# A change to a kernel

A Trainium2 kernel in raw Bass. Each change is traced through the code before it is run; then its result is given, and at the end why.

## The inputs

From the reference program:

~~~python
D_MODEL = 2048
BATCH = 1
SEQ = 256
DEPTH = 2
HEAD_DIM = 128
MIX_WIDTH = 2048
Q_BLOCK = 128
ROPE_THETA = 10000.0
EPS = 1e-6
MASKED = -1e30
FORCED = 1e9
NSA_HEADS = 8
NSA_KV_GROUPS = 2
NSA_CMP_LEN = 32
NSA_CMP_STRIDE = 16
NSA_CMP_HIDDEN = 256
NSA_SEL_LEN = 64
NSA_SEL_TOPN = 16
NSA_WINDOW = 512
DIFF_HEADS = 4
DIFF_QK_DIM = 64
DIFF_V_DIM = 128
DSA_HEADS = 12
DSA_KV_HEADS = 4
IDX_HEADS = 16
IDX_DIM = 64
DSA_TOPK_MAX = 256
MEM_HEADS = 4
MEM_LEN = 256
EVEN_SPLITS = (
    NSA_HEADS * HEAD_DIM,
    6 * NSA_KV_GROUPS * HEAD_DIM,
    NSA_HEADS * 3,
    NSA_HEADS * HEAD_DIM,
    DIFF_HEADS * 2 * DIFF_QK_DIM,
    DIFF_HEADS * 2 * DIFF_QK_DIM,
    DIFF_HEADS * DIFF_V_DIM,
    DIFF_HEADS * DIFF_V_DIM,
    MEM_HEADS * HEAD_DIM,
    MEM_HEADS * HEAD_DIM,
)
EVEN_IN = sum(EVEN_SPLITS)
ODD_IN = sum(ODD_SPLITS)
DEPTH_2 = 1
POOL_WIDTH = 1024
POOL_WINDOWS = (2, 4, 8, 16)
POOL_GROUPS = len(POOL_WINDOWS)
POOL_GROUP = POOL_WIDTH // POOL_GROUPS
def setup_inputs(seed=0):
    out = dict(first_inputs(seed))
    for name, value in second_inputs(seed + 1).items():
        if name != "x":
            out[name + "_2"] = value
    return out
def setup_inputs(seed=0):
    import zlib
    import numpy as np
    out = dict(_drawn_inputs(seed))
    spreads = {}
    factors = {'norm_gain': 3.049,
     'mem_norm_gain': 8.0,
     'mem_qk_gain': 8.0,
     'nsa_qk_gain': 8.0,
     'diff_qk_gain': 5.539,
     'diff_lambda': 7.103,
     'diff_subln_gain': 6.381,
     'dsa_qk_gain': 8.0,
     'g_mix_2': 4.806,
     'g_cross_2': 8.0,
     'g_mem_2': 8.0,
     'g_ffn_2': 64.0,
     'g_final_2': 7.839}
    for name, (base, spread) in spreads.items():
        noise = np.random.default_rng([zlib.crc32(name.encode()), seed]).standard_normal(out[name].shape)
        drawn = base * np.exp(spread * noise) if base else spread * noise
        out[name] = __import__('jax').numpy.asarray(drawn.astype(out[name].dtype))
    for name, factor in factors.items():
        out[name] = (out[name] * factor).astype(out[name].dtype)
    return out
~~~

## The kernel

This version passes the check below. Parts that the changes do not touch are left out, as marked.

~~~python
import math
from contextlib import ExitStack
import concourse.bass as bass
from concourse import mybir
import numpy as np
F32 = mybir.dt.float32
F32R = mybir.dt.float32r
BF16 = mybir.dt.bfloat16
I32 = mybir.dt.int32
U32 = mybir.dt.uint32
ALU = mybir.AluOpType
ACT = mybir.ActivationFunctionType
AX = mybir.AxisListType.X
P = 128
D = 2048
S = 256
NT = S // P
KC = D // P
DH = 128
EPS = 1e-6
# ... lines 21 to 26 stand in the diff
E1 = 128
EA_KV, EA_G, EA_Z, EB, EM, EVEN_IN = 1024, 2560, 2584, 3608, 5656, 6680
OI, OZ, OM, ODD_IN = 2560, 3664, 5200, 6224
def tables():
    f = np.float32
    out = {}
    out["ident"] = np.eye(P, dtype=f)
    t = np.arange(S)
    def rot(pos, half, theta):
        inv = (f(theta) ** (-np.arange(half, dtype=f) / f(half))).astype(f)
        ang = pos.astype(f)[:, None] * inv[None, :]
        c, s = np.cos(ang), np.sin(ang)
        return np.concatenate([c, c, -s, s], axis=1).astype(f)
# ... lines 40 to 68 left out
class Item:
    def __init__(self, src, shape):
        self.src, self.shape = src, shape
        self.size = int(np.prod(shape))
def build(nc, A, out):
    with ExitStack() as ctx:
        build_in(nc, A, out, ctx)
def build_in(nc, A, out, ctx):
    def sb(name, shape, dt=F32):
        return ctx.enter_context(nc.sbuf_tensor(name, shape, dt))
    def sem(name):
        return ctx.enter_context(nc.semaphore(name))
    ps = ctx.enter_context(nc.psum_tensor("ps", [P, 8, 512], F32))
    sb("to_2048", [P, 480])
# ... lines 83 to 91 stand in the diff
    work = sb("work", [P, WORK])
    ident = sb("ident", [P, P])
    identb = sb("identb", [P, P], BF16)
    causal = sb("causal", [P, NT, S], BF16)
    mask2 = sb("mask2", [P, NT, S], BF16)
    gains = sb("gains", [P, 7, KC])
    small = sb("small", [P, 256])
    def W(off, *shape):
        n = int(np.prod(shape))
        assert off + n <= WORK, (off, shape)
        v = work[:, off:off + n]
        if len(shape) == 2:
            v = v.rearrange("p (a b) -> p a b", a=shape[0])
# ... lines 105 to 108 left out
    hi_done = sem("hi_done")
    lo_done = sem("lo_done")
    item_used = sem("item_used")
    evac_act = sem("evac_act")
    evac_dve = sem("evac_dve")
# ... lines 114 to 116 left out
    norm_r = sem("norm_r")
# ... lines 118 to 190 left out
    class Gemm:
        def __init__(self, w, c0, c1, dst, step=COLS, order=(0, 1, 2, 3)):
# ... lines 193 to 196 left out
            self.act0, self.dve0 = evacs[-1]
            self.adds = dst is None
            for c in range(c0, c1, step):
# ... lines 200 to 202 left out
                for j in order if c == c0 else range(4):
                    at = 4 * KC // 4 * P * c + j * P * 4 * n
                    items.append(Item(w[at:at + P * 4 * n].rearrange("(p x) -> p x", p=P), (4, n)))
    class OutGemm:
        def __init__(self, w, parts, columns):
            self.first, self.parts = len(items) // 4, parts
            self.act0, self.dve0 = evacs[-1]
            self.steps = [[(j, c, j == part[0], j == part[-1]) for c in cols for j in part]
                          for part, cols in zip(parts, columns)]
            for j, c, _, _ in self.steps[0] + self.steps[1]:
                at = 4 * KC // 4 * P * COLS * c + j * P * 4 * COLS
                items.append(Item(w[at:at + P * 4 * COLS].rearrange("(p x) -> p x", p=P), (4, COLS)))
# ... lines 215 to 217 left out
    Y = W(0, NT, D)
# ... lines 219 to 223 left out
    B_PROJ = W(4096, NT, 2048)
    BQT, BKT = W(8192, 8, S), W(10240, 4, S)
    A_PROJ = W(11520, NT, 3608)
# ... lines 227 to 232 left out
    C_PROJ = W(4096, NT, 5200)
# ... lines 234 to 238 left out
    g_memkv = [None, None]
    g_m = [None, None]
    g_out = [None, None]
    g_memkv[0] = Gemm(part("mem_w_kv", 0), 0, 1024, ("split2", MKV, MV[0]))
    g_memkv[1] = Gemm(part("mem_w_kv", 1), 0, 1024, ("split2", MKV1, MV1))
    g_m[0] = Gemm(part("even_w", EM), 0, EVEN_IN - EM, M_PROJ)
    g_akv = Gemm(part("even_w", EA_KV), 0, EA_G - EA_KV, A_PROJ[:, :, EA_KV:EA_G])
    g_b = Gemm(part("even_w", EB), 0, EM - EB, B_PROJ)
# ... lines 247 to 250 left out
    for j in range(2):
        for q in range(4):
            items.append(Item(A["cmp_w1"][j, q], (8, CMP_HID)))
    g_gz = Gemm(part("even_w", EA_G), 0, EB - EA_G, A_PROJ[:, :, EA_G:EB], STEP_GZ)
    g_out[0] = OutGemm(part("w_out", 0), ((2, 3), (0, 1)), ((0, 1, 2, 3), (2, 3, 0, 1)))
    g_m[1] = Gemm(part("odd_w", OM), 0, ODD_IN - OM, M_PROJ, order=(2, 3, 0, 1))
    g_ci = Gemm(part("odd_w", OI), 0, OZ - OI, C_PROJ[:, :, OI:OZ], STEP_CI)
    g_c = Gemm(part("odd_w", 0), 0, OI, C_PROJ)
    g_cz = Gemm(part("odd_w", OZ), 0, OM - OZ, C_PROJ[:, :, OZ:OM])
# ... lines 260 to 314 left out
    def row_turn(src, gain, quarters=(0, 1, 2, 3), shift=0):
        blocks = []
        for k in [4 * q + e for q in quarters for e in (0, 2)]:
            blocks.append(([src[:, t, (k + i - shift) * P:(k + i - shift + 1) * P] for i in range(2) for t in range(NT)],
                           [(hT_hi[:, k + i], hT_lo[:, k + i], (i * S, (i + 1) * S),
# ... lines 320 to 364 left out
    plan["raw"] = head_turn(heads_of(A_PROJ, EA_KV, 4), RAWT)
# ... lines 366 to 384 left out
    ROPE_C = W(23952, 256)
    VIS = W(24208, NT, 16)
    CH = W(23440, 2, CMP_HID)
# ... lines 388 to 464 left out
    PQT = W(0, KC, S)
# ... lines 466 to 485 left out
    gsm = sb("gsm", [P, 4, P])
    LAM = W(11264, 4, 64)
    GFIN = W(16384, D)
    XG = W(4096, NT, 1024)
    posi = sb("posi", [P, NT], I32)
    inv2 = sb("inv2", [P, 16])
    block = ctx.enter_context(nc.Block())
    @block.sync
    def _(sp):
        for c, landing in ((0, mem_half), (D // 2, mem_in)):
            for t in range(NT):
                sp.dma_start(Y[:, t, c:c + D // 2], A["mem"][t * P:(t + 1) * P, c:c + D // 2]).then_inc(landing, 16)
        for n in range(n_static):
            it = items[n]
            if n == 0:
                sp.wait_ge(mem_half, 32)
# ... lines 502 to 508 stand in the diff
                for t in range(NT):
                    sp.dma_start(x[:, t], A["x"][0, t * P:(t + 1) * P]).then_inc(x_in, 16)
        uu = A["w_u_t"]
        vv = A["w_v_2"][0].rearrange("(r c) d -> c r d", c=E1)
        for n, (what, q) in enumerate(order):
# ... lines 514 to 520 stand in the diff
            sp.wait_ge(dve_out, t + 1)
            sp.dma_start(out[0, t * P:(t + 1) * P, 1024:2048], x[:, t, 1024:2048]).then_inc(out_done, 16)
    AT_MK_ROOTS, AT_MK_HEADS, AT_MK_TURN = 2, 3, 5
    AT_MEM_ROOTS, AT_MEM_HEADS, AT_MEM_TURN, AT_MEM = 2, 3, 4, 6
    AT_RAW, AT_K, AT_K_ROOTS, AT_K_HEADS = 13, 17, 19, 20
    AT_B_SQUARES, AT_B_ROOTS, AT_B_HEADS, AT_B_TURN, AT_B, AT_BLK = 24, 26, 27, 31, 35, 36
    AT_AQ, AT_AQ_ROOTS, AT_AQ_HEADS = 40, 42, 43
    AT_CH, AT_SUB, AT_SUB_ROOTS, AT_SUB_HEADS, AT_KCN, AT_ROWS = 47, 48, 49, 50, 49, 52
    AT_CMP, AT_CMP_ROOTS, AT_CMP_HEADS, AT_KCT, AT_GATES, AT_QK = 51, 52, 53, 56, 58, 57
    AT_DQ_TURN, AT_DILATED = 1, 5
    AT_C_SILU = 44
    AT_ANGLES, AT_POOL, AT_POOLED, AT_DQ, AT_DK = 6, 10, 14, 18, 26
    AT_ROPE, AT_TURN, AT_SCORES, AT_SQUARES, AT_C_KEYS, AT_ROOTS, AT_HEADS = 13, 17, 21, 26, 30, 36, 37
    class Steps:
# ... lines 535 to 551 left out
        def begin(self, g):
            self.slot, self.base = -1, g if isinstance(g, int) else 4 * g.first
# ... lines 554 to 574 left out
        def side(self, program, n):
            if program is not None:
                self.slot = n - self.base
# ... lines 578 to 583 left out
    def _(pe):
# ... lines 585 to 606 left out
            next(steps)
            turns[name][1] += 1
        def gemm(g, side=None, turned=None, turning=None):
            n_full = sum(w == g.step for w in g.widths)
            def group(i, q, width, turned=None, turning=None, order=(0, 1, 2, 3)):
                par = (g.first + q) % 2
                for j in range(4):
                    if turned:
                        pe.wait_ge(turn_dve, turn_counts[plan[turned].first + 2 * j + 2][1])
                    pe.wait_ge(lo_done, 4 * i + (4 * g.first + j + 1))
                    n = 4 * g.first + j
                    for k in range(4):
                        c = 4 * order[j] + k
# ... lines 620 to 627 stand in the diff
                    mm.then_inc(item_used, 1)
                    if turned and j == 0:
                        turn_pair(turned)
                    if turning and j in turning[1]:
                        turn_pair(turning[0])
                    if side is not None:
                        st.side(side, 4 * (g.first + i) + j)
            def emptied(i):
                if not isinstance(i, int) or g.dve0 + i - 1 > 0:
                    if not g.adds:
                        pe.wait_ge(evac_act, i + (g.act0 - 1))
                    pe.wait_ge(evac_dve, i + (g.dve0 - 1))
            pairs = n_full // 2 if n_full >= 4 and side is None and not turned and not turning else 0
# ... lines 641 to 655 left out
        def out_part(g, p, rows=None, ahead=0, turning=None, side=None):
            first, sum0, steps = g.part(p)
            for _ in range(ahead):
                turn_pair(rows)
            n_sum = sum0
            for m, (j, c, begins, ends) in enumerate(steps):
                n = first + m
                if begins:
                    pe.wait_ge(evac_act, g.act0 - (n_sum == 0))
                    pe.wait_ge(evac_dve, g.dve0 + n_sum - 1)
                if rows:
                    pe.wait_ge(turn_dve, turn_counts[plan[rows].first + 2 * g.parts[p].index(j) + 2][1])
                if g is g_out2 and p == 0:
                    pe.wait_ge(mix_lo, 4 * j + 4)
                pe.wait_ge(lo_done, n + 1)
                for k in range(4):
# ... lines 672 to 678 stand in the diff
                mm.then_inc(item_used, 1)
                n_sum += ends
                if ahead and m == 0 and len(g.parts[p]) > ahead:
                    turn_pair(rows)
                if turning and m in turning[1]:
                    turn_pair(turning[0])
                st.side(side, n)
        def turn(T):
            for _ in turn_steps(T):
                pass
        def turn_steps(T):
            for b, (srcs, outs) in enumerate(T.blocks):
                n = T.first + b
# ... lines 692 to 771 left out
        def cross_side():
            yield
            pe.wait_ge(evac_act, g_xk.act0 + 1)
# ... lines 775 to 783 left out
        def attended(T):
            pe.wait_ge(o_used, T.first + len(T.units))
        def qk_phases():
            for _ in range(3):
                st.meet()
        def cmp_gemm(side):
            for j in range(2):
                pe.wait_ge(evac_act, cmp_act0 - 1 + j)
                pe.wait_ge(evac_dve, cmp_dve0 - 1 + j)
                for q in range(4):
                    n = 4 * cmp_first + 4 * j + q
                    pe.wait_ge(lo_done, n + 1)
                    pe.wait_ge(blk_lo, 4 * j + q + 1)
# ... lines 797 to 804 stand in the diff
                        mm = pe.matmul(o, lo, wh, start=False, stop=last)
                    mm.then_inc(item_used, 1)
                    st.side(side, n)
        def first_side():
            yield from memory_side(0)
            yield from st.until(AT_RAW)
            pe.wait_ge(evac_act, g_akv.act0 + 1)
            pe.wait_ge(evac_dve, g_akv.dve0 + 1)
            attended(plan["am0"])
            yield from turn_steps(plan["raw"])
            yield from st.until(AT_B_TURN + 1)
            st.take()
            yield from turn_steps(plan["bq"])
# ... lines 818 to 823 left out
            pe.wait_ge(evac_act, cmp_act0 + 2)
# ... lines 825 to 908 left out
        gemm(g_memkv[0], turned="mem0")
        gemm(g_memkv[1], turning=("x0", (0, 1, 2)))
        side = keys_side()
        st.begin(g_m[0])
        gemm(g_m[0], side, turned="x0")
        st.rest(side)
        side = first_side()
        st.begin(g_akv)
        gemm(g_akv, side)
        gemm(g_b, side)
        gemm(g_aq, side)
        cmp_gemm(side)
        gemm(g_gz, side, turning=("y0a", (2, 3)))
# ... lines 922 to 928 left out
        gemm(g_m[1], turned="x1")
# ... lines 930 to 933 left out
        gemm(g_cz, side, turning=("y1a", (3,)))
# ... lines 935 to 966 left out
        st.meet()
        turn(plan["xq"])
        st.meet()
        attend(plan["ax"])
        st.meet()
        turn(plan["y3"])
        st.meet()
        for j in range(4):
            n = 4 * co_first + j
            pe.wait_ge(lo_done, n + 1)
            for t in range(NT):
                o = ps[:, 2 * (j % 2) + t, :]
                if j >= 2 and t == 0:
# ... lines 980 to 986 stand in the diff
            mm.then_inc(item_used, 1)
        def scaled_pair(q):
            pe.wait_ge(rows_act, q + 1)
            pe.wait_ge(rows_dve, q + 1)
            turn_pair("x4")
        pe.wait_ge(evac_dve, co_dve0 + 4)
        scaled_pair(0)
        scaled_pair(1)
        def key_scores(g):
            if g == 0:
                turned(plan["sk"])
            pe.wait_ge(evac_act, pq_act0 + g + 1)
            pe.wait_ge(evac_dve, pq_dve0 + g + 1)
# ... lines 1000 to 1008 left out
        for g in range(4):
            if g >= 2:
                pe.wait_ge(evac_act, pq_act0 + g - 1)
                pe.wait_ge(evac_dve, pq_dve0 + g - 1)
            for j in range(4):
                n = 4 * (pq_first + g) + j
                pe.wait_ge(lo_done, n + 1)
                if g == 0:
                    pe.wait_ge(turn_dve, turn_counts[plan["x4"].first + 2 * j + 2][1])
                for k in range(4):
                    for c in range(4):
                        o = ps[:, 2 * (g % 2) + c // 2, (c % 2) * S:(c % 2 + 1) * S]
                        a = k * 512 + c * P
# ... lines 1022 to 1032 stand in the diff
                    scaled_pair(j + 2)
                if g == 0 and j == 2:
                    turn(plan["sk"])
                if j == 2 and g > 0:
                    key_scores(g - 1)
        key_scores(3)
        st.meet()
        def activations(i, s, q):
            pe.wait_ge(lo_done, 4 * i + (u_first[q] + s + 1))
            if q > 0:
# ... lines 1043 to 1060 stand in the diff
            mm.then_inc(item_used, 1)
        def dense(i, s):
            n = s + 1
            b = s % 2
            pe.wait_ge(rows_ready, 4 * i + n)
            pe.wait_ge(hot_ready, 4 * i + n)
            pe.wait_ge(kept, 4 * i + n)
            for k in range(TG):
                o = ps[:, 2 + 2 * b + k // 4, (k % 4) * E1:(k % 4 + 1) * E1]
                for n in range(3):
                    mm = pe.matmul(o, hot_r[:, b, k // 2, :, k % 2], hot_g[:, b, k // 2, n, :, k % 2],
                                   start=n == 0, stop=n == 2)
            mm.then_inc(gate_ready, 1)
        def outputs(i, s, q, first, last):
            pe.wait_ge(lo_done, 4 * i + (v_first[q] + s + 1))
            pe.wait_ge(c_lo_done, 4 * i + (c_first[q] + s + 1))
            fresh = range(8) if q == 0 else range(2) if q <= LASTU else ()
            ends = range(2) if q < LASTU else range(8) if q > LASTU else ()
            for b in range(8):
# ... lines 1080 to 1086 stand in the diff
                if last and b < 7 and b in ends:
                    mm.then_inc(bank_done, 1)
            mm.then_inc(item_used, 1)
        LOOPS = QTR // RAW
        with pe.Fori(0, LOOPS) as i:
            for s in range(RAW):
                activations(i, s, 0)
        st.take()
        turn(plan["keys"])
        pe.drain().then_inc(gate_ready, 2)
        with pe.Fori(0, LOOPS) as i:
            for s in range(RAW):
                activations(i, s, 1)
# ... lines 1100 to 1136 left out
    ROPE = ROPE_A
    ROPE64 = W(23440, NT, 128)
    ROPE_IN = W(14496, NT, 256)
    ROPE64_IN = W(21632, NT, 128)
    @block.scalar
    def _(act):
        st = Steps(act, act_step)
        late = [0]
        sqs = [0]
        norms = [0]
        def load(dst, src):
            act.dma_start(dst, src).then_inc(late_in, 16)
            late[0] += 16
# ... lines 1150 to 1159 stand in the diff
                n = deferred.pop() + 2
                split(n // 4, n % 4, items[n].size if n < n_static else 2048)
        def ahead(n, last=False):
            settle()
            if last:
                deferred.append(n)
                return
            n += 2
            split(n // 4, n % 4, items[n].size if n < n_static else 2048)
        turns = {}
        def turn_pair(name):
            if name not in turns:
                turns[name] = turn_steps(plan[name])
            next(turns[name])
        def gemm(g, side=None, turned=None, turning=None, rows=None):
            def evac(i):
                if g.adds:
                    return
                act.wait_ge(item_used, 4 * (g.first + i) + 4)
                par, w = (g.first + i) % 2, g.widths[i]
                dst = g.dst[1 + i][:, 0, 0:w] if isinstance(g.dst, tuple) else g.dst[:, 0, i * g.step:i * g.step + w]
                act.wait_ge(norm_r, norms[0])
                act.activation(dst, ps[:, 2 * par, 0:w], ACT.Copy, scale=sm(NR)).then_inc(evac_act, 1)
# ... lines 1183 to 1221 left out
        def turn_steps(T):
            for b, (srcs, outs) in enumerate(T.blocks):
                n = T.first + b
                if T.split:
                    act.wait_ge(turn_ready, n + 1)
                    for hi, lo, (c0, c1), gain in outs:
                        act.activation(hi, ps[:, 4 + n % 4, c0:c1], ACT.Copy,
                                       scale=1.0 if gain is None else gain).then_inc(turn_act, 1)
                elif n % 2 == 0:
                    act.wait_ge(turn_ready, n + 1)
                    for dst, (r0, r1), (c0, c1), scale in outs:
# ... lines 1233 to 1235 left out
                        act.activation(dst, src, ACT.Copy, scale=scale or 1.0).then_inc(turn_act, 1)
# ... lines 1237 to 1241 left out
        def attend_steps(T):
            N = len(T.units)
            lag = 2 if T.aside and T.rework else 1
            for r in range(N + lag):
# ... lines 1246 to 1256 left out
                if r >= lag:
# ... lines 1258 to 1264 left out
                    act.activation(PTB[:, n % 2, 0:m], ps[:, pt, 0:m * P].rearrange("p (m q) -> p m q", m=m),
                                   ACT.Copy).then_inc(pt_ready, 1)
# ... lines 1267 to 1285 left out
                load(dst, src)
            tot = sum(j[1] for j in jobs)
            act.activation(sm(SS, tot), sm(SS, tot), ACT.Sqrt)
            if mid:
                mid()
            loaded()
            st.meet()
            if end:
                end()
            st.meet()
        def silu(ap):
            act.activation(ap, ap, ACT.Silu)
        def gain_rows(pairs):
            for slot, ap in pairs:
                load(gsm[:, slot, 0:ap.shape[-1]], ap.partition_broadcast(P))
        def keys_side():
            act.wait_ge(evac_dve, g_memkv[1].dve0 + 2)
            yield from squares(J_mk)
            yield from st.until(AT_MK_ROOTS - 1)
            yield from st.pair_at(AT_MK_ROOTS)
            tot = sum(j[1] for j in J_mk)
            act.activation(sm(SS, tot), sm(SS, tot), ACT.Sqrt)
            yield from st.pair_at(AT_MK_HEADS)
            yield from st.pair_at(AT_MK_TURN)
            yield from st.until(AT_MK_TURN + 1)
            yield from turn_steps(plan["mk0"])
            yield from turn_steps(plan["mk1"])
        def cross_side():
            yield
            yield from turn_steps(plan["xk"])
        def memory_side(l):
            loaded()
            act.wait_ge(evac_dve, g_m[l].dve0 + 2)
            yield from squares(J_mq)
            yield from st.pair_at(AT_MEM_ROOTS)
            tot = sum(j[1] for j in J_mq)
            act.activation(sm(SS, tot), sm(SS, tot), ACT.Sqrt)
            if l == 0:
                for kept, src in ((mk_kept, MK1), (mv_kept, MV1)):
                    act.dma_start(kept, src).then_inc(kv_out, 16)
                gain_rows([(0, A["diff_qk_gain"][0, 0]), (1, A["diff_qk_gain"][0, 1]), (2, A["nsa_qk_gain"][0, 2])])
                load(LAM.rearrange("p a b -> p (a b)"),
                     A["diff_lambda"][0].rearrange("a b -> (a b)").partition_broadcast(P))
                load(ROPE64, A["rope64"])
                load(ROPE_A, A["rope128"])
                load(PET, A["pe_t"])
                load(W2, A["cmp_w2"])
                load(ROPE_C, A["rope_cmp"])
# ... lines 1334 to 1340 left out
            yield from st.until(AT_MEM_TURN + 1)
            yield from turn_steps(plan[f"mq{l}"])
            yield from st.until(AT_MEM)
            yield from attend_steps(plan[f"am{l}"])
        def block(m):
            if m >= 2:
                act.wait_ge(item_used, 4 * cmp_first + m - 1)
            act.activation(c_hi[:, m % 2], WINDOWS[:, m // 4, m % 4 * S:(m % 4 + 1) * S], ACT.Copy).then_inc(blk_hi, 1)
        def first_side():
            yield from memory_side(0)
            act.wait_ge(kv_out, 32)
            yield from st.until(AT_RAW)
            yield from turn_steps(plan["raw"])
            loaded()
            yield from st.until(AT_K - 1)
            yield from st.pair_at(AT_K)
            act.wait_ge(evac_dve, g_akv.dve0 + 3)
            yield from squares(J_ak)
            yield from st.until(AT_K_ROOTS - 1)
            yield from st.pair_at(AT_K_ROOTS)
            tot = sum(j[1] for j in J_ak)
            act.activation(sm(SS, tot), sm(SS, tot), ACT.Sqrt)
            yield from st.pair_at(AT_K_HEADS)
            yield from st.until(AT_B_SQUARES)
            act.wait_ge(evac_dve, g_b.dve0 + 2)
            yield from squares(J_b)
            yield from st.until(AT_B_ROOTS - 1)
            yield from st.pair_at(AT_B_ROOTS)
            tot = sum(j[1] for j in J_b)
            act.activation(sm(SS, tot), sm(SS, tot), ACT.Sqrt)
            gain_rows([(2, A["diff_subln_gain"][0])])
            yield from st.pair_at(AT_B_HEADS)
            act.activation(sm(LAMC, 2), sm(LAMC + 2, 2), ACT.Exp)
            yield from st.until(AT_B_TURN - 1)
            yield from st.pair_at(AT_B_TURN)
            gain_rows([(j, A["nsa_qk_gain"][0, j]) for j in range(2)])
            block(0)
            block(1)
            yield from st.until(AT_B_TURN + 1)
            yield from turn_steps(plan["bq"])
# ... lines 1381 to 1387 left out
            for m in range(2, 8):
                block(m)
                next(steps)
                if st.slot == AT_AQ:
                    act.wait_ge(evac_act, g_aq.act0 + 2)
# ... lines 1393 to 1422 left out
            yield from st.pair_at(AT_CMP)
            yield from squares(J_cmp)
            yield from st.until(AT_CMP_ROOTS - 1)
            yield from st.pair_at(AT_CMP_ROOTS)
            act.activation(sm(SS, 2), sm(SS, 2), ACT.Sqrt)
            for g in range(2):
                for r in range(4):
                    act.dma_start(VBD[64 * g + 16 * r:64 * g + 16 * r + N_CMP, r * P:(r + 1) * P], VCR[0:N_CMP, g]
                                  ).then_inc(vbd_in, 16)
            yield from st.pair_at(AT_CMP_HEADS)
            yield from st.until(AT_KCT)
            yield from turn_steps(plan["kct"])
            yield from st.until(AT_QK)
            yield from turn_steps(plan["aq"])
            yield from turn_steps(plan["ak"])
            yield from st.until(AT_GATES)
            act.wait_ge(evac_dve, g_gz.dve0 + 3)
            act.activation(GATE, A_PROJ[:, :, EA_G:EA_Z], ACT.Sigmoid)
            silu(A_PROJ[:, :, EA_Z:EB])
        def compressed(r):
            if r == 2:
                act.wait_ge(comp_soft, 1)
                act.activation(PC, PC, ACT.Exp).then_inc(comp_exp, 1)
            if r == 6:
                act.wait_ge(comp_mm, 2)
                act.activation(PCT, ps[:, 3, 0:2 * P].rearrange("p (t k) -> p t k", t=NT), ACT.Copy
                               ).then_inc(comp_turned, 1)
        def dilated_side():
            yield from st.until(AT_DQ_TURN - 1)
            yield from turn_steps(plan["dq"])
            yield from turn_steps(plan["dk"])
            yield from st.until(AT_DILATED - 1)
            yield from st.meet_at(AT_DILATED)
            yield from attend_steps(plan["ad"])
        def pool_side():
# ... lines 1458 to 1465 left out
            for b in range(2):
                act.activation(MIXT[:, 2 * b:2 * b + 2], ps[:, 4 + b, :].rearrange("p (a t) -> p a t", a=2), ACT.Copy)
# ... lines 1468 to 1474 left out
        def index_side():
# ... lines 1476 to 1485 left out
            for v in range(16):
# ... lines 1487 to 1490 left out
                if v % 2 == 1 and st.slot == AT_SQUARES - 1:
                    yield from st.pair_at(AT_SQUARES)
                    act.wait_ge(evac_act, g_c.act0 + 3)
                    act.wait_ge(evac_dve, g_c.dve0 + 3)
                    sums = squares(J_c, SQ_C)
                elif v % 2 == 1:
                    if st.slot in (AT_SQUARES, AT_SQUARES + 1):
                        next(sums)
                    yield
            yield from st.until(AT_C_KEYS)
            load(ROPE_IN, A["rope128"])
            act.wait_ge(evac_act, g_c.act0 + 4)
            act.wait_ge(evac_dve, g_c.dve0 + 4)
            yield from sums
            loaded()
            yield from st.until(AT_ROOTS - 1)
            yield from st.pair_at(AT_ROOTS)
            tot = sum(j[1] for j in J_c)
            act.activation(sm(SS, tot), sm(SS, tot), ACT.Sqrt)
            yield from st.pair_at(AT_HEADS)
            yield from st.until(AT_C_SILU)
            act.wait_ge(evac_dve, g_cz.dve0 + 3)
            for t in range(NT):
                silu(C_PROJ[:, t, 3664:5200])
                yield
        load(ident[:], A["ident"])
        load(gains[:], A["gains"])
        gain_rows([(3, A["mem_qk_gain"][0, 0]), (1, A["mem_qk_gain"][0, 1]), (2, A["mem_qk_gain"][1, 1])])
        loaded()
        st.meet()
        act.dma_start(W(SCR, NT, S), A["causal"]).then_inc(const_in, 16)
        act.dma_start(W(SCR + 1024, P), A["ident"]).then_inc(const_in, 16)
        act.activation(sm(144), sm(145), ACT.Copy)
        turn_pair("mem0")
        turn_pair("mem0")
        split(0, 0, 2048)
        turn_pair("mem0")
        deferred.append(-1)
        gemm(g_memkv[0], turned="mem0", rows=Y)
        gemm(g_memkv[1], turning=("x0", (0, 1, 2)))
        side = keys_side()
        st.begin(g_m[0])
        gemm(g_m[0], side, turned="x0", rows=x)
        st.rest(side)
        side = first_side()
        st.begin(g_akv)
        gemm(g_akv, side)
        gemm(g_b, side)
        gemm(g_aq, side)
        def hidden(j):
            act.wait_ge(item_used, 4 * cmp_first + 4 * j + 4)
            act.activation(CH[0:32, j], ps[0:32, 2 * ((cmp_first + j) % 2), 0:CMP_HID], ACT.Silu).then_inc(evac_act, 1)
# ... lines 1543 to 1549 left out
        gemm(g_gz, side, turning=("y0a", (2, 3)))
# ... lines 1551 to 1561 left out
        gemm(g_m[1], turned="x1", rows=x)
# ... lines 1563 to 1566 left out
        gemm(g_cz, side, turning=("y1a", (3,)))
# ... lines 1568 to 1587 left out
        for c in range(8):
            act.wait_ge(mix_ready, c // 2 + 1)
            act.activation(hT_hi[:, c], ps[:, 4 + c // 2, (c % 2) * S:(c % 2 + 1) * S], ACT.Copy,
# ... lines 1591 to 1629 left out
        def scale_rows(q):
            act.activation(Y[:, 0, q * 512:(q + 1) * 512], x[:, 0, q * 512:(q + 1) * 512], ACT.Copy, scale=sm(NR)
# ... lines 1632 to 1638 left out
        def pq_evac(g):
            act.wait_ge(item_used, 4 * (pq_first + g) + 4)
            act.activation(PQT[:, 4 * g:4 * g + 2], ps[:, 2 * (g % 2), :].rearrange("p (a t) -> p a t", a=2),
                           ACT.Copy).then_inc(evac_act, 1)
        def take_scores(g):
            act.wait_ge(key_ready, 2 * g + 1)
            act.activation(SC[:, 0, 4 * g:4 * g + 4], ps[:, 4 + 2 * g % 4, :].rearrange("p (a t) -> p a t", a=4),
                           ACT.Copy).then_inc(key_act, 1)
# ... lines 1647 to 1661 left out
        def activate(i, s, q):
# ... lines 1663 to 1667 left out
            act.wait_ge(item_used, 4 * i + (u_first[q] + s + 1))
# ... lines 1669 to 1671 left out
        def keep(i, s):
            act.wait_ge(gate_used, 4 * i + (s + 3))
            act.wait_ge(gates_out[s % 2], 32 * i + 16 * (s // 2 + 1))
            act.activation(STAGE[:, s % 2].rearrange("p (e t) -> p e t", t=TG),
                           ps[:, 2 + 2 * (s % 2):4 + 2 * (s % 2), :].rearrange("p a (t e) -> p e (a t)", t=TG // 2)[:, QTR:E1],
                           ACT.Copy).then_inc(kept, 1)
# ... lines 1678 to 1701 left out
        def high(i, s, q):
            if not isinstance(i, int) or 4 * i + s >= 2 or q > LASTU:
                act.wait_ge(item_used, 4 * i + (v_first[q] + s - 1))
            act.activation(c_hi[:, s % 2], CTS[q % 2][:, bass.ds(4 * i + s, 1)].rearrange("p a t -> p (a t)"),
                           ACT.Copy).then_inc(c_hi_done, 1)
# ... lines 1707 to 1719 left out
        for q in range(PARTS):
            def v_step(i, s, last):
                if not (last and s == 3):
# ... lines 1723 to 1725 left out
                if not (last and (s >= 2 and q == PARTS - 1 or s == 3 and q != LASTU)):
# ... lines 1727 to 1763 left out
        for t in range(NT):
            act.wait_ge(fin_r, t + 1)
            act.wait_ge(fin_mul, 2 * t + 2)
            act.activation(x[:, t, 0:1024], XG[:, t], ACT.Copy, scale=sm(136 + t)).then_inc(act_out, 1)
# ... lines 1768 to 1771 left out
    def _(pool):
        pool.wait_ge(fin_in, 16)
        for t in range(NT):
            for b in range(4 * t, 4 * t + 2):
                pool.wait_ge(fin_add, b + 1)
                piece = slice((b % 4) * 512, (b % 4 + 1) * 512)
                pool.tensor_tensor(XG[:, t, piece], x[:, t, piece], GFIN[:, piece], ALU.mult).then_inc(fin_mul, 1)
    @block.vector
    def _(dve):
        st = Steps(dve, dve_step)
        done = st.done
        sqs = [0]
        reworked = [0]
# ... lines 1785 to 1791 stand in the diff
            if deferred:
                n = deferred.pop() + 2
                split(n // 4, n % 4, items[n].size if n < n_static else 2048)
        def ahead(n, last=False):
            settle()
            if last:
                deferred.append(n)
                return
            n += 2
            split(n // 4, n % 4, items[n].size if n < n_static else 2048)
        turns = {}
        def turn_pair(name):
            if name not in turns:
                turns[name] = turn_steps(plan[name])
            next(turns[name])
        def gemm(g, side=None, turned=None, turning=None, normed=False):
            def evac(i):
                dve.wait_ge(item_used, 4 * (g.first + i) + 4)
# ... lines 1810 to 1814 left out
                else:
                    dst = g.dst[1 + i][:, 1, 0:w] if isinstance(g.dst, tuple) else g.dst[:, 1, i * g.step:i * g.step + w]
# ... lines 1817 to 1832 left out
        def out_part(g, p, rows=None, fore=0, turning=None, side=None):
            first, sum0, steps = g.part(p)
            n_sum = sum0
            def evac(m):
                dve.wait_ge(item_used, first + m + 1)
                for t in range(NT):
                    xs = x[:, t, steps[m][1] * COLS:(steps[m][1] + 1) * COLS]
# ... lines 1840 to 1855 left out
        def norm_part(slot, short):
            if slot == (1 if short else 3):
                norms[0] += 1
                dve.wait_ge(norm_sum, 2 * norms[0])
                dve.tensor_scalar(sm(NSUM, 2), sm(NSUM, 2), 1.0 / D, EPS, ALU.mult, ALU.add).then_inc(norm_var, 1)
# ... lines 1861 to 1971 left out
        def qk_steps(jobs, mid, rope_table, at=None, off0=0, scratch=(SQ, TA, TB_, TAB)):
# ... lines 1973 to 2003 left out
            for k, ((src, n, dh, g, scale, rope, where), o) in enumerate(zip(jobs, offs)):
# ... lines 2005 to 2007 left out
                if rope:
                    if table_of != (g, where == "cmp"):
# ... lines 2010 to 2012 left out
                        base = rope_table if dh == DH else ROPE64
                        if where == "cmp":
                            tab, base = W(table, 1, 2 * dh), ROPE_C.unsqueeze(1)
# ... lines 2016 to 2018 left out
                        dve.tensor_tensor(tab[:, :, 0:dh], base[:, :, 0:dh], bb(gb), ALU.mult)
                        dve.tensor_tensor(tab[:, :, dh:dh + half], base[:, :, dh:dh + half], bb(gb[:, half:dh]),
                                          ALU.mult)
                        done(dve.tensor_tensor(tab[:, :, dh + half:2 * dh], base[:, :, dh + half:2 * dh],
# ... lines 2023 to 2081 left out
        def first_side():
# ... lines 2083 to 2085 left out
            yield from turn_steps(plan["raw"])
            raw_turn = plan["raw"]
# ... lines 2088 to 2317 left out
        gemm(g_memkv[0], turned="mem0", normed=True)
# ... lines 2319 to 2321 left out
        gemm(g_memkv[1], turning=("x0", (0, 1, 2)))
        side = keys_side()
        st.begin(g_m[0])
        gemm(g_m[0], side, turned="x0", normed=True)
        st.rest(side)
        side = first_side()
        st.begin(g_akv)
        gemm(g_akv, side)
        gemm(g_b, side)
# ... lines 2331 to 2334 left out
        gemm(g_gz, side, turning=("y0a", (2, 3)))
# ... lines 2336 to 2344 left out
        gemm(g_m[1], turned="x1", normed=True)
# ... lines 2346 to 2349 left out
        gemm(g_cz, side, turning=("y1a", (3,)))
# ... lines 2351 to 2365 left out
        for c in range(8):
            dve.wait_ge(mix_hi, c - c % 2 + 2)
            dve.scalar_tensor_tensor(out=hT_lo[:, c], in0=ps[:, 4 + c // 2, (c % 2) * S:(c % 2 + 1) * S],
                                     scalar=sm(176 + c), in1=hT_hi[:, c].bitcast(F32), op0=ALU.mult,
# ... lines 2370 to 2389 left out
        for j in range(4):
            ahead(4 * co_first + j, j == 3)
            dve.wait_ge(item_used, 4 * co_first + j + 1)
# ... lines 2393 to 2399 left out
        dve.tensor_scalar(sm(NSUM, 2), sm(NSUM, 2), 1.0 / D, EPS, ALU.mult, ALU.add).then_inc(norm_var, 1)
# ... lines 2401 to 2412 left out
        def pq_evac(g):
            dve.wait_ge(item_used, 4 * (pq_first + g) + 4)
# ... lines 2415 to 2545 left out
        def add_halves(i, s, q):
            dve.wait_ge(item_used, 4 * i + (u_first[q] + s + 1))
            dve.tensor_reduce(CTS[q % 2][:, bass.ds(4 * i + s, 1)].rearrange("p a t -> p (a t)"),
                              ps[:, s % 2, :].rearrange("p (n t) -> p t n", n=2), AX, ALU.add).then_inc(sums_done, 1)
        def weave():
            def step(i, s, last=False):
                if not (last and s == RAW - 1):
# ... lines 2553 to 2562 left out
        def u_part(q):
            def step(i, s, last=False):
                if not (last and s == RAW - 1):
# ... lines 2566 to 2569 left out
                elif not isinstance(i, int) or i > 0:
# ... lines 2571 to 2592 left out
        for q in range(PARTS):
# ... lines 2594 to 2597 left out
            def v_step(i, s, last):
                if not (last and s == 3):
# ... lines 2600 to 2602 left out
                if not (last and (s >= 2 and q == PARTS - 1 or s == 3 and q != LASTU)):
# ... lines 2604 to 2625 left out
            def bank_ends(b):
                if b < 7:
                    dve.wait_ge(bank_done, 2 * min(q, LASTU) + b + 1)
                else:
                    dve.wait_ge(item_used, v_first[q] + QTR)
# ... lines 2631 to 2638 left out
        def variance(t):
            dve.wait_ge(fin_sum, 4 * t + 4)
            done(dve.tensor_reduce(sm(136 + t), sm(128 + 4 * t, 4), AX, ALU.add))
            dve.tensor_scalar(sm(136 + t), sm(136 + t), 1.0 / D, EPS, ALU.mult, ALU.add).then_inc(fin_var, 1)
# ... lines 2643 to 2662 left out
def kernel(**inputs):
# ... lines 2664 to 2669 left out
    a["gains"] = c(np.concatenate(rows).reshape(7, KC, P).transpose(2, 0, 1))
# ... lines 2671 to 2676 left out
    def cut(w, step=COLS):
        rows, width = w.shape
        out_ = []
        for c0 in range(0, width, step):
# ... lines 2681 to 2688 left out
    for c0, c1, step in ((EM, EVEN_IN, COLS), (EB, EM, COLS), (EA_KV, EA_G, COLS), (0, EA_KV, COLS), (EA_G, EB, STEP_GZ)):
        a[f"even_w.{c0}"] = cut(w[:, c0:c1], step)
    w = a.pop("odd_w_in")[0]
    for c0, c1, step in ((OM, ODD_IN, COLS), (OI, OZ, STEP_CI), (0, OI, COLS), (OZ, OM, COLS)):
# ... lines 2693 to 2697 left out
    a["cmp_w1"] = c(a.pop("nsa_cmp_w1")[0].reshape(2, 4, 8, P, CMP_HID).transpose(0, 1, 3, 2, 4)).reshape(2, 4, P, 2048)
    a["w_u_t"] = c(a.pop("w_u_2")[0].reshape(E1, E1, KC, P).transpose(1, 3, 2, 0)).reshape(E1, P, KC * E1)
# ... lines 2700 to 2706 left out
    o = nc.dram_tensor("out_0", (1, S, D), F32, kind="ExternalOutput").ap()
# ... lines 2708 to 2710 left out
~~~

## The check

Each version is built for the chip and then run in the instruction-level simulator with its race detector on. The run must end, and the outputs must be finite and agree with the reference within bounds. A version can fail by a data race, a semaphore race, a deadlock, NaN or inf, wrong values, a read of memory that it has not written, or a refusal by the build. The simulator fills memory that was never written with NaN and refuses most reads of bytes that still belong to an earlier tile. The race detector takes semaphore waits and drains, with what follows from them, as order. Queue order serves between TensorE's matmuls and transposes, except in the row-tile case below; on another engine it does not order a compute instruction's write after an earlier compute instruction's read, whatever the distance. It also counts as data races, when nothing orders them, two engines on one PSUM bank and 32-partition quadrant, reads included; two matmuls from different row tiles of one tiling mode into one bank and quadrant; and two Pool instructions in which different Q7 cores both read or both write the same 16 partitions, the cores being counted from each operand's start partition. A wait on an engine's compute instruction covers its earlier compute instructions. Most reads of SBUF or PSUM bytes last written under another tensor's name are refused, padding included.

## Change 1, to the kernel above

~~~diff
--- before.py
+++ after.py
@@ -21,6 +21,7 @@
 MASKED = -1e30
 TAKEN = -3e38
 RAW = 4
+RAW_AT = 4096 + 4 * (NT * D + KC * 2 * S)
 COLS = 512
 STEP_GZ, STEP_CI = 352, 368
 N_CMP, CMP_STRIDE, CMP_LEN, CMP_HID = 15, 16, 32, 256
@@ -83,9 +84,9 @@
     x = sb("x", [P, NT, D])
     hT = sb("hT", [P, KC, 2, S], F32R)
     hT_hi, hT_lo = hT[:, :, 0], hT[:, :, 1]
-    raw = sb("raw", [P, RAW, 2048])
-    w_hi = sb("w_hi", [P, 2, 2048], F32R)
-    w_lo = sb("w_lo", [P, 2, 2048], F32R)
+    w_lo = sb("w_lo", [P, RAW, 2048], F32R)
+    w_hi = sb("w_hi", [P, RAW, 2048], F32R)
+    raw = nc.alloc_sbuf_tensor_at("raw", [P, RAW, 2048], F32, offset=RAW_AT)
     c_hi = sb("c_hi", [P, 2, S], F32R)
     c_lo = sb("c_lo", [P, 2, S], F32R)
     WORK = 24928
@@ -502,7 +503,7 @@
             if n == 2:
                 sp.wait_ge(mem_in, 32)
             if n >= RAW:
-                sp.wait_ge(lo_done, n - RAW + 1)
+                sp.wait_ge(item_used, n - RAW + 1)
             dst = raw[:, n % RAW, 0:it.size]
             sp.dma_start(dst, it.src).then_inc(landed[n % RAW], 16)
             if n == RAW - 1:
@@ -514,7 +515,7 @@
             base, src = n_static + QTR * n, uu if what == "U" else vv
             with sp.Fori(0, QTR // RAW) as i:
                 for s in range(RAW):
-                    sp.wait_ge(lo_done, 4 * i + (base + s - RAW + 1))
+                    sp.wait_ge(item_used, 4 * i + (base + s - RAW + 1))
                     sp.dma_start(raw[:, s], src[bass.ds(4 * i + (q * QTR + s), 1)].rearrange("a p c -> p (a c)")
                                  ).then_inc(landed[s], 16)
         for t in range(NT):
@@ -620,8 +621,8 @@
                         for t in range(NT):
                             o = ps[:, 2 * par + t, 0:width]
                             hi, lo = hT_hi[:, c, t * P:(t + 1) * P], hT_lo[:, c, t * P:(t + 1) * P]
-                            wh = w_hi[:, j % 2, k * width:(k + 1) * width]
-                            wl = w_lo[:, j % 2, k * width:(k + 1) * width]
+                            wh = w_hi[:, j, k * width:(k + 1) * width]
+                            wl = w_lo[:, j, k * width:(k + 1) * width]
                             pe.matmul(o, hi, wh, start=(j + k == 0), stop=False)
                             pe.matmul(o, hi, wl, start=False, stop=False)
                             mm = pe.matmul(o, lo, wh, start=False, stop=(j == 3 and k == 3))
@@ -672,7 +673,7 @@
                     for t in range(NT):
                         o = ps[:, 2 * ((g.first + n_sum) % 2) + t, :]
                         hi, lo = hT_hi[:, 4 * j + k, t * P:(t + 1) * P], hT_lo[:, 4 * j + k, t * P:(t + 1) * P]
-                        wh, wl = w_hi[:, n % 2, k * COLS:(k + 1) * COLS], w_lo[:, n % 2, k * COLS:(k + 1) * COLS]
+                        wh, wl = w_hi[:, n % RAW, k * COLS:(k + 1) * COLS], w_lo[:, n % RAW, k * COLS:(k + 1) * COLS]
                         pe.matmul(o, hi, wh, start=begins and k == 0, stop=False)
                         pe.matmul(o, hi, wl, start=False, stop=False)
                         mm = pe.matmul(o, lo, wh, start=False, stop=ends and k == 3)
@@ -797,8 +798,8 @@
                     for l in range(8):
                         o = ps[0:32, 2 * ((cmp_first + j) % 2), 0:CMP_HID]
                         hi, lo = c_hi[:, q % 2, l * 32:l * 32 + 32], c_lo[:, q % 2, l * 32:l * 32 + 32]
-                        wh = w_hi[:, n % 2, l * CMP_HID:(l + 1) * CMP_HID]
-                        wl = w_lo[:, n % 2, l * CMP_HID:(l + 1) * CMP_HID]
+                        wh = w_hi[:, n % RAW, l * CMP_HID:(l + 1) * CMP_HID]
+                        wl = w_lo[:, n % RAW, l * CMP_HID:(l + 1) * CMP_HID]
                         first, last = q + l == 0, q == 3 and l == 7
                         pe.matmul(o, hi, wh, start=first, stop=False)
                         pe.matmul(o, hi, wl, start=False, stop=False)
@@ -980,7 +981,7 @@
                     pe.wait_ge(evac_dve, co_dve0 + j - 1)
                 for k in range(4):
                     hi, lo = hT_hi[:, k, t * P:(t + 1) * P], hT_lo[:, k, t * P:(t + 1) * P]
-                    wh, wl = w_hi[:, n % 2, k * 512:(k + 1) * 512], w_lo[:, n % 2, k * 512:(k + 1) * 512]
+                    wh, wl = w_hi[:, n % RAW, k * 512:(k + 1) * 512], w_lo[:, n % RAW, k * 512:(k + 1) * 512]
                     pe.matmul(o, hi, wh, start=(k == 0), stop=False)
                     pe.matmul(o, hi, wl, start=False, stop=False)
                     mm = pe.matmul(o, lo, wh, start=False, stop=(k == 3))
@@ -1022,11 +1023,11 @@
                         first = j + k == 0 and c % 2 == 0
                         last = j == 3 and k == 3
                         kc = 4 * j + k
-                        pe.matmul(o, w_hi[:, n % 2, a:a + P], hT_hi[:, kc], start=first, stop=False,
+                        pe.matmul(o, w_hi[:, n % RAW, a:a + P], hT_hi[:, kc], start=first, stop=False,
                                   skip_group_check=True)
-                        pe.matmul(o, w_hi[:, n % 2, a:a + P], hT_lo[:, kc], start=False, stop=False,
+                        pe.matmul(o, w_hi[:, n % RAW, a:a + P], hT_lo[:, kc], start=False, stop=False,
                                   skip_group_check=True)
-                        mm = pe.matmul(o, w_lo[:, n % 2, a:a + P], hT_hi[:, kc], start=False, stop=last,
+                        mm = pe.matmul(o, w_lo[:, n % RAW, a:a + P], hT_hi[:, kc], start=False, stop=last,
                                        skip_group_check=True)
                 mm.then_inc(item_used, 1)
                 if g == 0 and j < 2:
@@ -1043,18 +1044,18 @@
                 pe.wait_ge(sums_done, 4 * i + ((q - 1) * QTR + s + 1))
                 for k0 in range(0, KC, 2):
                     for k in (k0, k0 + 1):
-                        pe.matmul(ps[:, s % 2, :], w_hi[:, s % 2, k * P:(k + 1) * P],
+                        pe.matmul(ps[:, s % 2, :], w_hi[:, s, k * P:(k + 1) * P],
                                   hT[:, k].rearrange("p n t -> p (n t)"), start=(k == 0), stop=False,
                                   skip_group_check=True)
                     for k in (k0, k0 + 1):
-                        mm = pe.matmul(ps[:, s % 2, 0:S], w_lo[:, s % 2, k * P:(k + 1) * P], hT_hi[:, k], start=False,
+                        mm = pe.matmul(ps[:, s % 2, 0:S], w_lo[:, s, k * P:(k + 1) * P], hT_hi[:, k], start=False,
                                        stop=(k == KC - 1), skip_group_check=True)
                 mm.then_inc(item_used, 1)
                 return
             pe.wait_ge(gelu_done, 4 * i + (s + 1))
             o = ps[:, s % 2, 0:S]
             for k in range(KC):
-                wh, wl = w_hi[:, s % 2, k * P:(k + 1) * P], w_lo[:, s % 2, k * P:(k + 1) * P]
+                wh, wl = w_hi[:, s, k * P:(k + 1) * P], w_lo[:, s, k * P:(k + 1) * P]
                 pe.matmul(o, wh, hT_hi[:, k], start=(k == 0), stop=False)
                 pe.matmul(o, wh, hT_lo[:, k], start=False, stop=False)
                 mm = pe.matmul(o, wl, hT_hi[:, k], start=False, stop=(k == KC - 1))
@@ -1080,7 +1081,7 @@
                 t, n = b // 4, b % 4
                 o = ps[:, b, :]
                 ch, cl = c_hi[:, s % 2, t * P:(t + 1) * P], c_lo[:, s % 2, t * P:(t + 1) * P]
-                wh, wl = w_hi[:, s % 2, n * 512:(n + 1) * 512], w_lo[:, s % 2, n * 512:(n + 1) * 512]
+                wh, wl = w_hi[:, s, n * 512:(n + 1) * 512], w_lo[:, s, n * 512:(n + 1) * 512]
                 pe.matmul(o, ch, wh, start=first and b in fresh, stop=False, skip_group_check=True)
                 pe.matmul(o, ch, wl, start=False, stop=False, skip_group_check=True)
                 mm = pe.matmul(o, cl, wh, start=False, stop=last and b in ends, skip_group_check=True)
@@ -1150,10 +1151,8 @@
         def loaded():
             act.wait_ge(late_in, late[0])
         def split(q, s, size):
-            if not isinstance(q, int) or 4 * q + s >= 2:
-                act.wait_ge(item_used, 4 * q + (s - 1))
             act.wait_ge(landed[s], 16 * q + 16)
-            act.activation(w_hi[:, s % 2, 0:size], raw[:, s, 0:size], ACT.Copy).then_inc(hi_done, 1)
+            act.activation(w_hi[:, s, 0:size], raw[:, s, 0:size], ACT.Copy).then_inc(hi_done, 1)
         deferred = []
         def settle():
             if deferred:
@@ -1785,7 +1784,7 @@
         norms = [0]
         def split(q, s, size):
             dve.wait_ge(hi_done, 4 * q + (s + 1))
-            dve.tensor_tensor(w_lo[:, s % 2, 0:size], raw[:, s, 0:size], w_hi[:, s % 2, 0:size].bitcast(F32),
+            dve.tensor_tensor(w_lo[:, s, 0:size], raw[:, s, 0:size], w_hi[:, s, 0:size].bitcast(F32),
                               ALU.subtract).then_inc(lo_done, 1)
         deferred = []
         def settle():
~~~

### Trace

1. Hunks in order.
- New constant `RAW_AT`.
- `w_lo` and `w_hi` grow from 2 to 4 slots. `raw` becomes a tensor placed at a fixed offset.
- SP's static feed waits on `item_used` instead of `lo_done`.
- SP's loop feed gets the same swap.
- PE `gemm` indexes weight slots by `j`.
- `out_part`, `cmp_gemm`, the cross-output loop and the PQ loop use `n % RAW`.
- `activations` and `outputs` use `s`.
- ACT `split` loses its `item_used` wait and writes slot `s`.
- DVE `split` uses slot `s`.

2. Addresses. `RAW_AT = 4096 + 4 * (NT * D + KC * 2 * S)` = 4096 + 4*(4096 + 8192) = 53248. `x` takes 16384 bytes per partition and `hT` 32768, which is 49152 together, and `w_lo` follows directly. So `raw` coincides with `w_lo` exactly if `x` starts at byte 4096. Before `x` stands `sb("to_2048", [P, 480])`, 1920 bytes. A start of 2176 gives 4096, while a start of 128 gives 2048. The allocator's first address is not printed, and the Trainium skill does not say it. Both starts fit a pad to a multiple of 2048. The constant 4096 says that the address of `x` was taken as known. This stays the one unproved number.

3. What if the start were 2048? Then `w_lo` would be at 51200 and `raw[s]` would cover the last 6144 bytes of `w_lo[s]` and the first 2048 of `w_lo[s+1]`. DMA into slot 0 would then collide with slot 1's residues. That would be a race or a refused read. It depends wholly on the unseen base, so the next steps take the exact overlay.

4. Space. Old: `raw` 4*8192 = 32768, plus `w_hi` 16384 and `w_lo` 16384, total 65536. New from the allocator: `w_lo` 32768 and `w_hi` 32768, total 65536. `c_hi` and everything after it keep their addresses if the placed tensor takes nothing from the running allocator, as its explicit offset suggests. There is no growth. `w_lo` begins where `raw` began before.

5. One item through the overlay, n = 0, slot 0. SP writes `raw[:, 0]` and increments `landed[0]`. ACT waits `landed[s], 16 * q + 16` = 16, reads `raw`, writes `w_hi[:, 0]` and increments `hi_done`. DVE waits `hi_done` 1, reads `raw` and `w_hi`, and writes `w_lo[:, 0]` over the same bytes. Can DVE overwrite `raw` while ACT still reads it? The increment sits on the ACT instruction itself, so `hi_done` at 1 means that read is finished.

6. In-place subtraction: `out` and `in0` have the same start, type width and step. The vector page's overlap trouble comes from the two-port mode of single-source ops on partial overlap. `tensor_tensor` has no two-port mode, and fp32 runs at 1x, so each element is read before its own address is written. Both SBUF inputs start at partition 0, so no quadrant trouble arises. Operand types match the old code: `raw` F32, `w_hi` bitcast to F32, output F32R.

7. Names on the bytes. The DMA writes under `raw`. ACT and DVE read under `raw`, then DVE writes under `w_lo`, and PE reads under `w_lo`. The next DMA writes `raw` again. Is any size wider than its writer? Items use `0:it.size`, and `split` uses `items[n].size`; in `g_gz` the width is at most 352, so at most 1408 elements, and PE reads `k*width` to `(k+1)*width`, inside 4n. Stale tails are never read. In the loops all three accesses span the full 2048.

8. Reuse, n = 4, slot 0. SP waits `item_used, n - RAW + 1` = 1, which PE raises on item 0's last matmul. PE's earlier matmuls are covered, being complete in order. So the DMA overwrites `w_lo[0]` only after PE has read it. Item 0's matmuls came after `lo_done` 1, so DVE's read of `raw` is behind as well. Middle, n = 41: the wait is 38, items 0 to 37 used, and slot 41 % 4 = 1 was item 37's. This closes exactly.

9. Does losing `act.wait_ge(item_used, 4 * q + (s - 1))` free `w_hi` too early? ACT for n = 4 waits `landed[0]` at 32. That needs the DMA of item 4, hence `item_used` at 1, hence PE finished with `w_hi[0]`. The DVE subtraction read `w_hi[0]` before `lo_done` 1, also behind PE's item 0. DVE for n = 4 inherits the chain through `hi_done` 5. The order follows by transitivity, which the detector accepts.

10. Other things the removed wait may have ordered. The old wait gave ACT and DVE item n-2 complete; now only n-4. PSUM evacuation has its own wait: `act.wait_ge(item_used, 4 * (g.first + i) + 4)`. `block(m)` has `item_used, 4 * cmp_first + m - 1`; `high` has its own too, as do `hidden`, `pq_evac` and `activate`. Turn outputs wait on `turn_ready`, raised by PE after its earlier reads of `hT`. DVE's `evac` and `add_halves` wait `item_used` directly. Some bodies are left out, so a hidden reliance cannot be excluded, but no printed access leans on it.

11. Slot agreement in PE. `gemm`: absolute item 4*(g.first+i)+j, modulo 4 is `j`, the slot that `split(n // 4, n % 4, …)` filled. `cmp_gemm`: 4*cmp_first+4*j+q gives q = n % 4. The cross loop gives j and the PQ loop gives j. `outputs` and `activations` run `s` in range(RAW); the SP loop writes `raw[:, s]` for the same items, with `landed[s]`. The producer's and consumer's `s` were already equal modulo 4, since `landed[s]` and 4*i+s indexing demand it.

12. Semaphore race on `landed[s]`? The next increment on slot 0 comes after `item_used` 1, itself after ACT passed its wait for 16 and split. Only one DMA per slot is in flight, and a wait for 32 needs both complete. The skill's one-semaphore-per-slot warning is met.

13. Deadlock. ACT's `ahead(n)` splits n+2, formerly requiring item n used; now it requires item n-2 used through the DMA. That is weaker than before. SP's new wait is on items that the old split already required before `lo_done`. First trips n = 0 to 3 wait on no `item_used`. The last loop trip waits `item_used` three below its index, which PE reaches without that item. No cycle appears.

14. Weighing. Reuse, in-place order, names and slots all close on the printed lines. The riskiest new access is the DMA into `raw` over live `w_lo`, closed by `sp.wait_ge(item_used, n - RAW + 1)`, provided the overlay is exact. The remaining risks are the base address behind 4096, which would give a race, and a builder refusal of overlapping tensors. The forecast is that it passes, with that reserve.

Verdict before the run: it passes the check (chance of passing: 70 in 100).

### Result

The version failed with a data race.

~~~text
RaceCondition: Single-core race (core 0)
READ(work) without proper synchronization with prior op WRITE(work) which is Activation instruction #479, but this READ is only synchronized with Activation instructions through #478.
Prior Instruction I-12671 : ACT Activation wait:S[norm_r]>=3 out=[dt.float32@work_set+8784:[[24928, 128], [1, 512]]] in=[dt.float32@ps_set:[[4096, 128], [1, 512]], 0, dt.float32@small_set+190:[[256, 128], [1, 1]], 0] func=ActivationFunctionType.Copy  update:S[evac_act]++1
Current Instruction I-12683 : ACT Activation wait:S[evac_dve]>=39 out=[dt.float32@work_set+7760:[[24928, 128], [1, 1536]]] in=[dt.float32@work_set+7760:[[24928, 128], [1, 1536]], 0, 1, 0] func=ActivationFunctionType.Silu 
~~~

## Trying a fix

The message sets two ScalarE instructions on `work` against each other. The Silu covers +7760 for 1536: `C_PROJ[:, 0, 3664:5200]`, as 4096 + 3664 = 7760. The Copy wrote +8784 for 512, which is 7760 + 1024: the third `g_cz` column group, evacuated by ScalarE itself. Before `silu`, ScalarE waits only for `evac_dve`, here 39, which covers VectorE's half. Its own Copy, #479, stays unproved. Formerly the deleted `act.wait_ge(item_used, 4 * q + (s - 1))` likely brought back the PE's `evac_act` wait; the new chain through `landed` reaches two items less far. Step 10 missed this. A repair needs `evac_act` at `g_cz.act0 + 3` at the reader; restoring the split's wait would undo the change. The sigmoid and silu after `g_gz`, also three groups, have the same gap.

~~~diff
--- before.py
+++ after.py
@@ -1436,4 +1436,5 @@
             yield from turn_steps(plan["ak"])
             yield from st.until(AT_GATES)
+            act.wait_ge(evac_act, g_gz.act0 + 3)
             act.wait_ge(evac_dve, g_gz.dve0 + 3)
             act.activation(GATE, A_PROJ[:, :, EA_G:EA_Z], ACT.Sigmoid)
@@ -1509,4 +1510,5 @@
             yield from st.pair_at(AT_HEADS)
             yield from st.until(AT_C_SILU)
+            act.wait_ge(evac_act, g_cz.act0 + 3)
             act.wait_ge(evac_dve, g_cz.dve0 + 3)
             for t in range(NT):
~~~

`act0` counts the evacuations before a gemm, and both gemms have three groups, so +3 covers the last Copy. The reported Copy precedes the Silu in program order, and the `g_gz` one must as well, so ScalarE does not wait for its own future. ScalarE alone raises the semaphore, so no increment races. The overlay has run this far. The remaining risk is a later access in left-out lines, in the loops above all, that also leaned on the deleted wait. Chance of passing: 70 in 100.

The patched version passed the check.

The run confirms that the wait at `g_cz` clears the reported race, and nothing later is reported; the patched version was not run on a chip. It cures the fault, as `evac_act` is raised by the writer, and keeps the overlay. The failing run had got past the `g_gz` readers, which ScalarE reaches earlier, without a report there, so "have the same gap" is not borne out: the added `g_gz` wait may be redundant. In the printed lines, `keys_side`, `memory_side`, `squares(J_ak)` and `squares(J_b)` also wait on `evac_dve` alone, and the passing run reports no race there; the body of `squares` is left out. The old carrier was a guess at left-out lines.

## Why change 1 failed

The rule is the check's: outside TensorE, queue order does not order one engine's read after its own earlier write; a wait, a chain of waits or a drain has to.

Before the change, PE raised `item_used` for later items only after its own waits, which reach back to ScalarE's evacuations directly or through a chain of waits, so ScalarE learnt from its split that its evacuations had finished. Proof of the last one's end could come that way only from a later item. The exact carrier is likely an output-GEMM item; its call is not printed.

Chip: unclear. The vector page measured a stale same-engine read for a ScalarE accumulator output, but not for this tile pair, and what ran between them is unprinted.

The trace in hindsight. Step 10 went wrong. It asked the right question and counted n-2 against n-4 correctly, but then checked PSUM evacuations, `block(m)`, `high` and turns for their own waits, and concluded "no printed access leans on it". It never took up ScalarE reading what ScalarE itself had evacuated.

The printed lines showed where to look: `evac` ends in `.then_inc(evac_act, 1)`, and the `g_c` reads in `index_side` wait on both `evac_act` and `evac_dve`, while the `silu` after `g_cz` in the same function waits on one.

Step 14 therefore ranked the wrong risk first. The overlay doubted in steps 2 and 3 is unchanged in the patched version, which passes. Of the deciding steps, 8 and 9 hold.

To carry over. When a wait on another engine's counter is removed or weakened, list the engine's reads of its own earlier results, and its writes over bytes that it read or wrote earlier, and check that a wait, a chain of waits or a drain still reaches the earlier access. A wait on a different engine's evacuations reaches it only if those are themselves ordered after that access.
